# A change to a kernel

A Trainium2 kernel in Tile for eight cores. Each change is traced through the code before it is run; then its result is given, and at the end why.

## The inputs

From the reference program:

~~~python
D_MODEL = 1024
BATCH = 1
SEQ = 512
DEPTH = 1
PLE_DIM = 256
ATTN_WIDTH = D_MODEL // 2
CONV_WIDTH = D_MODEL - ATTN_WIDTH
ATTN_HEAD_DIM = 64
N_ATTN_HEADS = ATTN_WIDTH // (2 * ATTN_HEAD_DIM)
ATTN_V_DIM = 2 * ATTN_HEAD_DIM
QK_COLS = N_ATTN_HEADS * 2 * ATTN_HEAD_DIM
V_COLS = N_ATTN_HEADS * ATTN_V_DIM
IN_COLS = 2 * QK_COLS + V_COLS + 2 * CONV_WIDTH
CONV_KERNEL = 31
ROPE_THETA = 10000.0
Q_BLOCK = 128
N_PEER_HEADS = 8
N_KEYS = 128
N_EXPERTS = N_KEYS * N_KEYS
PEER_TOPK = 16
PEER_QUERY_DIM = 256
PEER_HALF = PEER_QUERY_DIM // 2
PEER_CHUNK = 128
EPS = 1e-6
kernel_name = "hymba_conv_diffattn_peer_ple"
_drawn_inputs = setup_float32
def setup_float32(seed: int = 0) -> dict:
    key = jax.random.key(0)
    ks = jax.random.split(key, 24)
    f32 = jnp.float32
    nrm = lambda k, shape, s: jax.random.normal(k, shape, f32) * s
    gain = lambda k, shape: 1.0 + 0.02 * jax.random.normal(k, shape, f32)
    L, D = DEPTH, D_MODEL
    return {
        "x": nrm(ks[0], (BATCH, SEQ, D), 1.0),
        "p": nrm(ks[1], (DEPTH, BATCH, SEQ, PLE_DIM), 1.0),
        "attn_norm_g": gain(ks[2], (L, D)),
        "w_in": nrm(ks[3], (L, D, IN_COLS), D ** -0.5),
        "lambda_q1": nrm(ks[4], (L, ATTN_HEAD_DIM), 0.1),
        "lambda_k1": nrm(ks[5], (L, ATTN_HEAD_DIM), 0.1),
        "lambda_q2": nrm(ks[6], (L, ATTN_HEAD_DIM), 0.1),
        "lambda_k2": nrm(ks[7], (L, ATTN_HEAD_DIM), 0.1),
        "subln_g": gain(ks[8], (L, ATTN_V_DIM)),
        "conv_w": nrm(ks[9], (L, CONV_KERNEL, CONV_WIDTH), CONV_KERNEL ** -0.5),
        "conv_b": nrm(ks[10], (L, CONV_WIDTH), 0.02),
        "conv_ln_g": gain(ks[11], (L, CONV_WIDTH)),
        "conv_ln_b": nrm(ks[12], (L, CONV_WIDTH), 0.02),
        "w_out": nrm(ks[13], (L, D, D), D ** -0.5),
        "ffn_norm_g": gain(ks[14], (L, D)),
        "peer_wq": nrm(ks[15], (L, D, N_PEER_HEADS * PEER_QUERY_DIM), D ** -0.5),
        "peer_keys": nrm(ks[16], (L, 2, N_KEYS, PEER_HALF), PEER_HALF ** -0.5),
        "peer_u": nrm(ks[17], (L, N_EXPERTS, D), D ** -0.5),
        "peer_v": nrm(ks[18], (L, N_EXPERTS, D), N_PEER_HEADS ** -0.5),
        "ple_norm_g": gain(ks[19], (L, D)),
        "ple_w_gate": nrm(ks[20], (L, D, D), D ** -0.5),
        "ple_w_proj": nrm(ks[21], (L, PLE_DIM, D), PLE_DIM ** -0.5),
        "final_norm_g": gain(ks[22], (D,)),
    }
def setup_float32(seed=0):
    import zlib
    import numpy as np
    out = dict(_drawn_inputs(seed))
    spreads = {}
    factors = {'subln_g': 8.811,
     'conv_ln_g': 10.033,
     'conv_ln_b': 19.228,
     'ffn_norm_g': 7.935,
     'ple_norm_g': 200.0,
     'final_norm_g': 22.378}
    for name, (base, spread) in spreads.items():
        noise = np.random.default_rng([zlib.crc32(name.encode()), seed]).standard_normal(out[name].shape)
        drawn = base * np.exp(spread * noise) if base else spread * noise
        out[name] = __import__('jax').numpy.asarray(drawn.astype(out[name].dtype))
    for name, factor in factors.items():
        out[name] = (out[name] * factor).astype(out[name].dtype)
    return out
def setup_inputs():
    return {k: jnp.asarray(v).astype(jnp.bfloat16) for k, v in setup_float32(0).items()}
~~~

## The kernel

This version passes the check below. Parts that the changes do not touch are left out, as marked.

~~~python
import numpy as np
import ml_dtypes
import concourse.bass as bass
from concourse import mybir
AL = mybir.AluOpType
AF = mybir.ActivationFunctionType
BF = mybir.dt.bfloat16
F32 = mybir.dt.float32
U32 = mybir.dt.uint32
AX = mybir.AxisListType
RG = [list(range(8))]
EIGHT = ("core_a", "core_b", "hbm")
# ... lines 13 to 22 left out
def _tables():
# ... lines 24 to 37 left out
    ident = np.eye(128, dtype=np.float32)
    id2 = np.concatenate([np.eye(64), np.eye(64)], axis=0)
    iot = np.tile(np.arange(128, dtype=np.float32)[None], (128, 1))
    ir = np.tile(np.repeat(np.arange(16, dtype=np.float32), 16)[None], (128, 1))
    cb = np.concatenate([ident, perm, sel.reshape(128, 64), id2, iot, ir], axis=1).astype(bf)
# ... lines 43 to 52 left out
    cu = np.concatenate([np.tile(np.arange(128), 4), np.tile(np.array(codes), 2)]).astype(np.uint32)
    cu = np.tile(cu[None], (128, 1))
# ... lines 55 to 67 left out
NC = sum(a * b for _, a, b in CAND)
def kernel(tc, ins, outs):
    nc = tc.nc
    V, S, P, T, Y = nc.vector, nc.scalar, nc.gpsimd, nc.tensor, nc.sync
# ... lines 72 to 76 left out
    cu_d = nc.inline_tensor(cu_n, "t_cu")
    sc_d = nc.inline_tensor(sc_n, "t_sc")
    mk_d = nc.inline_tensor(mk_n, "t_mk")
    def after(ins_, other):
        tc.add_manual_dep(ins_.ins, other.ins.name,
# ... lines 82 to 84 left out
    def bulk(out, in_, hold=None):
        d = Y.dma_start(out=out, in_=in_)
        if hold is not None:
            after(d, hold)
        elif len(queue) >= 3:
            after(d, queue[-3])
        queue.append(d)
    def exch(dst, src, pattern, gather=False, **sizes):
        with tc.collective(replica_groups=RG, shared_outs=[dst], sems=1) as cc:
            kw = dict(repeat=pattern) if gather else dict(rearrange=pattern)
            inc = cc.remote_dma_broadcast_einops(dst, src, remote_sem=cc.sems[0], sizes=sizes or None, **kw)
            cc.wait_inc(cc.sems[0], inc, acquire=[dst])
    with tc.sbuf_pool(name="const", bufs=1) as cp, \
         tc.sbuf_pool(name="big", bufs=1) as bp, \
         tc.psum_pool(name="ps", bufs=1) as ps, \
         tc.manual_schedule(engines={ET.PE, ET.DVE, ET.Activation, ET.Pool, ET.SP}):
        def pmm(name="mm", shape=(128, 512), dt=F32):
            return ps.tile(list(shape), dt, name=name, tag="mm", bufs=3)
        def ptp(shape, dt=BF):
            return ps.tile(list(shape), dt, name="tp", tag="tp", bufs=1)
# ... lines 105 to 108 left out
        UT = bp.tile([128, 8, 2048], BF, name="UT")
        wo = bp.tile([128, 8, 1024], BF, name="wo", tag="wog")
        wq = bp.tile([128, 8, 256], BF, name="wq")
        kyT = cp.tile([128, 2, 128], BF, name="kyT")
# ... lines 113 to 120 stand in the diff
        cf = cp.tile([128, 256], F32, name="cf")
        cu = cp.tile([128, 512 + 2 * NC], U32, name="cu")
        ident, perm, sel = cb[:, 0:128], cb[:, 128:256], cb[:, 256:320].rearrange("p (j t) -> p j t", j=2)
        id2, iot, ir = cb[:, 320:384], cb[:, 384:512], cb[:, 512:768].rearrange("p (r k) -> p r k", r=16)
        pair, identf = cf[:, 0:128], cf[:, 128:256]
        ones = cp.tile([128, 128], F32, name="ones")
# ... lines 127 to 137 stand in the diff
        lam = cp.tile([128, 2], F32, name="lam")
        nlam = cp.tile([128, 1], F32, name="nlam")
        sc = cp.tile([128, 2], F32, name="sc")
        cbb = cp.tile([128, 1], BF, name="cbb")
        cbf = cp.tile([128, 1], F32, name="cbf")
        V.memset(mhalf[:], -0.5)
        V.memset(epst[:], EPS)
        V.memset(vrow2[:].bitcast(U32), 0)
        V.memset(ones[:], 1.0)
        V.memset(onesb[:], 1.0)
        def pw(ms, nm):
            rs = cp.tile(list(ms.shape), F32, name="rs" + nm)
            P.tensor_tensor(rs[:], ms, mhalf[: ms.shape[0], : ms.shape[1]], AL.pow)
            return rs
        def rstd_from(ss, scale, nm):
            ms = cp.tile([ss.shape[0], ss.shape[1]], F32, name="ms" + nm)
            V.tensor_scalar(ms[:], ss, scale, EPS, AL.mult, AL.add)
            return pw(ms[:], nm)
        uv = ins["peer_u"][0].rearrange("(a p) f -> p a f", p=128)
        ur = [None] * 16
        def load_u(a, hold=None):
            ur[a] = bp.tile([128, 1024], BF, name="uv%d" % a, tag="uv", bufs=16)
            bulk(ur[a][:], uv[:, a], hold)
        ucount = [0]
        def ugrp(n, eng):
            for _ in range(n):
                a, hf = divmod(ucount[0], 2)
                ucount[0] += 1
                pu = put([128, 4, 128])
                for k in range(4):
                    kk = hf * 4 + k
                    T.transpose(pu[:, k], ur[a][:, kk * 128:(kk + 1) * 128], ident)
                dst = UT[:, hf * 4:hf * 4 + 4, a * 128:(a + 1) * 128]
                if eng == "S" or (eng == "B" and hf):
                    S.copy(dst, pu[:])
                else:
                    V.tensor_copy(dst, pu[:])
        with tc.sbuf_pool(name="pa", bufs=1) as pa:
            xs = pa.tile([128, 4, 1024], BF, name="xs")
            W = pa.tile([128, 8, 512], BF, name="W")
            cst = pa.tile([128, 2, 512], F32, name="cst")
            mk = pa.tile([128, 2, 512], BF, name="mk")
            xv = ins["x"][0]
# ... lines 181 to 189 stand in the diff
            for b in range(4):
                off = s_ * 256 + b * 128 if b < 2 else (1 - s_) * 256 + (b - 2) * 128
                Y.dma_start(out=xs[:, b], in_=xv[bass.ds(off, 128), :])
            wv = ins["w_in"][0].rearrange("(k p) c -> p k c", p=128)
            Y.dma_start(out=W[:, :, 128:256], in_=wv[:, :, bass.ds(h_ * 128 + 512, 128)])
            Y.dma_start(out=W[:, :, 0:128], in_=wv[:, :, bass.ds(h_ * 128, 128)])
            Y.dma_start(out=cst[:, :, 0:256], in_=cs_d[:, :, bass.ds(s_ * 256, 256)])
# ... lines 197 to 208 stand in the diff
            Y.dma_start(out=sc[:], in_=sc_d[bass.ds(s_, 1), :, :].rearrange("o p b -> (o p) b"))
            Y.dma_start(out=cbb[0:64], in_=ins["conv_b"][0].rearrange("(c o) -> c o", o=1))
            Y.dma_start(out=cbb[64:128], in_=ins["conv_b"][0].rearrange("(c o) -> c o", o=1))
            for i, n in enumerate(["lambda_q1", "lambda_k1", "lambda_q2", "lambda_k2"]):
                Y.dma_start(out=lamv[:, i], in_=ins[n][0:1, :].to_broadcast([128, 64]))
            Y.dma_start(out=slg[:], in_=ins["subln_g"][0:1, :].to_broadcast([128, 128]))
            Y.dma_start(out=cf[:], in_=cf_d[:, :])
            x2 = xv.rearrange("(b t) d -> t b d", b=2)
            for dq in range(4):
                Y.dma_start(out=xo[dq * 32:dq * 32 + 32], in_=x2[bass.ds(pid * 32, 32), :, dq * 256:dq * 256 + 256])
# ... lines 219 to 232 stand in the diff
            junk = pa.tile([128, 1024], BF, name="junk")
            junk2 = pa.tile([128, 1024], BF, name="junk2")
            aT = pa.tile([128, 8, 512], BF, name="aT")
            pts = {}
            def finish_norm(b, two=False):
                P.tensor_tensor(msx[:, b:b + 1], ss[:, b:b + 1], epst[:], AL.add)
                if two:
                    P.tensor_tensor(msx[:, b:b + 1], msx[:, b:b + 1], ss[:, b + 1:b + 2], AL.add)
                P.tensor_tensor(rsx[:, b:b + 1], msx[:, b:b + 1], mhalf[:, 0:1], AL.pow)
            def scale_x(b):
                V.tensor_scalar(xs[:, b], xs[:, b], rsx[:, b:b + 1], None, AL.mult)
            def transpose_x(b):
                for hk in range(2):
                    if b % 2 == 0:
                        pts[b // 2, hk] = put([128, 4, 256]) if b < 2 else pmm("pt", (128, 4, 256), BF)
                    for k in range(4):
                        kk = hk * 4 + k
                        T.transpose(pts[b // 2, hk][:, k, (b % 2) * 128:(b % 2) * 128 + 128], xs[:, b, kk * 128:(kk + 1) * 128], ident)
            def evac_x(hb):
                for kk in range(8):
                    dst, src = aT[:, kk, hb * 256:hb * 256 + 256], pts[hb, kk // 4][:, kk % 4]
                    if kk % 2:
                        S.activation(dst, src, AF.Copy, scale=gT[:, kk:kk + 1])
                    else:
# ... lines 257 to 279 stand in the diff
            qk = pa.tile([128, 768], BF, name="qk")
            zb = pa.tile([128, 768], BF, name="zb")
            t1 = pa.tile([128, 768], F32, name="t1")
            t2 = pa.tile([128, 768], F32, name="t2")
            th = pa.tile([64, 512], F32, name="th")
            vt = pa.tile([128, 4, 128], BF, name="vt")
            D = pa.tile([128, 16, 64], BF, name="D")
# ... lines 287 to 290 left out
            pzk = pmm("pz")
            for k in range(8):
                T.matmul(pzk[:], W[:, k, 128:256], aT[:, k], start=k == 0, stop=k == 7)
            pzq = psm((128, 256), name="pzq")
            for k in range(8):
                T.matmul(pzq[:], W[:, k, 0:128], aT[:, k, 0:256], start=k == 0, stop=k == 7)
            S.copy(zb[:, 256:768], pzk[:])
            S.activation(zb[:, 0:256], pzq[:], AF.Copy, scale=-0.125)
# ... lines 299 to 304 stand in the diff
            T.matmul(prq[:], perm, zb[:, 0:256], start=True, stop=True)
            V.tensor_tensor(t2[:, 256:768], prk[:], cst[:, 1], AL.mult)
            V.tensor_tensor(qk[:, 256:768], t1[:, 256:768], t2[:, 256:768], AL.add)
            V.tensor_tensor(t2[:, 0:256], prq[:], cst[:, 1, 0:256], AL.mult)
            V.tensor_tensor(qk[:, 0:256], t1[:, 0:256], t2[:, 0:256], AL.add)
            pcg = pmm("pcg", (64, 512))
# ... lines 311 to 319 stand in the diff
                sm = pa.tile([128, 512], F32, name="sm_", bufs=4)
                V.tensor_tensor_reduce(sm[:], tile[:], mk[:, b], 1.0, 3.0e38, AL.add, AL.min, mx[:, i:i + 1])
                pe = pa.tile([128, 512], BF, name="pe", bufs=4)
                S.activation(pe[:], sm[:], AF.Exp, bias=mx[:, i:i + 1], scale=-1.0, accum_out=zz[:, i:i + 1])
                pes.append(pe)
            scores(0, 0, pmm("pS"))
            scores(0, 1, pmm("pS"))
# ... lines 327 to 334 stand in the diff
            for b in range(2):
                V.tensor_scalar(U[0:64, b, 0:30], U[0:64, 1 - b, 256:286], sc[0:64, b:b + 1], None, AL.mult)
            V.tensor_copy(U[64:128, :, 0:285], U[0:64, :, 1:286])
            scores(1, 0, put([128, 512], F32))
            scores(1, 1, put([128, 512], F32))
            pvv = pmm("pv", (128, 4, 128))
            def v_mm(b):
                for k in range(8):
                    T.matmul(pvv[:, b], aT[:, k, b * 128:(b + 1) * 128], W[:, k, 256:384], start=k == 0, stop=k == 7)
# ... lines 344 to 346 left out
            for m in range(16):
                for b in range(2):
                    T.matmul(pyc[b * 64:b * 64 + 64, :], D[:, m], U[:, b, 2 * m:2 * m + 256], start=m == 0, stop=m == 15)
            v_mm(2)
            v_mm(3)
            ys = pa.tile([128, 256], BF, name="ys")
# ... lines 353 to 362 stand in the diff
            rz = pa.tile([128, 4], F32, name="rz")
            def combine(b):
                V.reciprocal(rz[:, 2 * b:2 * b + 2], zz[:, 2 * b:2 * b + 2])
                V.tensor_tensor(rz[:, 2 * b + 1:2 * b + 2], rz[:, 2 * b + 1:2 * b + 2], nlam[:], AL.mult)
                p1 = pa.tile([128, 512], BF, name="p1", bufs=2)
                V.tensor_scalar(p1[:], pes[2 * b + 1][:], rz[:, 2 * b + 1:2 * b + 2], None, AL.mult)
                pc = pa.tile([128, 512], BF, name="pc", bufs=2)
                V.scalar_tensor_tensor(pc[:], pes[2 * b][:], rz[:, 2 * b:2 * b + 1], p1[:], AL.mult, AL.add)
                return pc
            def tr_p(pc):
                pT = ptp([128, 4, 128])
                for kb in range(4):
                    T.transpose(pT[:, kb], pc[:, kb * 128:(kb + 1) * 128], ident)
                pcT = pa.tile([128, 4, 128], BF, name="pcT", bufs=2)
                return pT, pcT
            def pv_mm(b, pcT):
                pO = pmm("pO", (128, 128))
                for kb in range(4):
                    T.matmul(pO[:], pcT[:, kb], vt[:, kb], start=kb == 0, stop=kb == 3)
                so = pa.tile([128, 1], F32, name="so", bufs=2)
                S.activation(junk[:, :128], pO[:], AF.Square, accum_out=so[:])
                return pO, so
            def sub_norm(b, pO, so):
# ... lines 386 to 405 stand in the diff
            V.tensor_tensor(yq[:], yv, yv, AL.mult)
            sub_norm(1, pO1, so1)
            pst = psm([64, 2])
            for w, src in ((0, yv), (1, yq)):
                for k in range(4):
                    T.matmul(pst[:, w:w + 1], src[:, k], onesb[:], start=k == 0, stop=k == 3)
            oTs = pa.tile([128, 256], BF, name="oTs")
            pTo = ptp([128, 256])
            T.transpose(pTo[:, 0:128], on[:, 0], ident)
            T.transpose(pTo[:, 128:256], on[:, 1], ident)
            st = pa.tile([64, 4], F32, name="st")
            V.tensor_scalar(st[:, 0:2], pst[:], 1.0 / 512, None, AL.mult)
            V.scalar_tensor_tensor(st[:, 2:3], st[:, 0:1], st[:, 0:1], st[:, 1:2], AL.mult, AL.subtract)
            rl = rstd_from(st[:, 2:3], -1.0, "ln")
            V.tensor_copy(oTs[:], pTo[:])
            exch(oT[:], oTs[:], "R p (S i) -> S p R i", S=8)
            ugrp(2, "S")
            dg = pa.tile([64, 2, 64], F32, name="dg")
            V.tensor_scalar(dg[:, 0], identf[0:64, 0:64], rl[:], None, AL.mult)
            V.tensor_scalar(dg[:, 1], dg[:, 0], st[:, 0:1], None, AL.mult)
            pbc = psm([128, 2, 64])
            T.matmul(pbc[:].rearrange("p a t -> p (a t)"), ones[0:64, :], dg[:].rearrange("p a t -> p (a t)"), start=True, stop=True)
            yn = pa.tile([128, 4, 64], F32, name="yn")
            yt = pa.tile([128, 4, 64], F32, name="yt")
            V.tensor_tensor(yn[:], yv, pbc[:, 0:1, :].to_broadcast([128, 4, 64]), AL.mult)
            V.tensor_tensor(yn[:], yn[:], pbc[:, 1:2, :].to_broadcast([128, 4, 64]), AL.subtract)
            yz = pa.tile([128, 4, 64], F32, name="yz")
# ... lines 433 to 439 stand in the diff
            for c in range(2):
                T.transpose(pk[:, c * 128:(c + 1) * 128], kyr[:, c], ident)
# ... lines 442 to 454 stand in the diff
                V.tensor_tensor(h1[:, b], ph[:, b], xo[:, b], AL.add)
                S.activation(junk[:, b * 256:b * 256 + 256], h1[:, b], AF.Square, accum_out=sh[:, b:b + 1])
            pss = psm([128, 2])
            T.matmul(pss[:], pair, sh[:], start=True, stop=True)
# ... lines 459 to 492 stand in the diff
                Y.dma_start(out=po[b * 32:b * 32 + 32], in_=ins["p"][0, 0][bass.ds(pid * 32 + b * 256, 32), :])
            bulk(wp[:], ins["ple_w_proj"][0].rearrange("(k p) c -> p k c", p=128))
            for a in range(16):
                t = bp.tile([128, 1024], BF, name="uv%d" % (a + 16), tag="uv", bufs=16)
                bulk(t[:], vv[:, a])
                VV.append(t)
            wgv = ins["ple_w_gate"][0].rearrange("(k p) c -> p k c", p=128)
            for k in range(0, 8, 2):
                bulk(wg[:, k:k + 2], wgv[:, k:k + 2])
            fg = ins["final_norm_g"].rearrange("(o d) -> o d", o=1)
            for dq in range(4):
                Y.dma_start(out=fing[dq * 32:dq * 32 + 32], in_=fg[:, dq * 256:dq * 256 + 256].to_broadcast([32, 256]))
            psc = []
            for b in range(2):
                pscore = pmm("psc", (128, 2, 2, 128))
                for q in range(2):
                    for c in range(2):
                        T.matmul(pscore[:, q, c], qT[:, c, (b * 2 + q) * 128:(b * 2 + q + 1) * 128], kyT[:, c], start=True, stop=True)
                psc.append(pscore)
            sps = []
            for b in range(2):
                sp = pb.tile([128, 2, 2, 128], F32, name="sp", tag="ysd", bufs=2)
                V.scalar_tensor_tensor(sp[:].rearrange("p a c n -> p (a c n)").bitcast(U32), psc[b][:].rearrange("p a c n -> p (a c n)").bitcast(U32),
                                       0xFFFFFF80, cu[:, 0:512], AL.bitwise_and, AL.bitwise_or)
                sps.append(sp)
# ... lines 518 to 525 stand in the diff
                sv = pb.tile([128, 2, 2, 16], F32, name="sv", bufs=2)
                for rnd in range(2):
                    for q in range(2):
                        for c in range(2):
                            V.max(sv[:, q, c, rnd * 8:rnd * 8 + 8], sp[:, q, c])
# ... lines 531 to 534 left out
                eu = pb.tile([128, 2, 2, 16], U32, name="eu", bufs=2)
                V.tensor_scalar(eu[:], sv[:].bitcast(U32), 127, None, AL.bitwise_and)
                cd = pb.tile([128, 2, NC], F32, name="cd", bufs=2)
                o = 0
                for i0, ni, nj in CAND:
                    V.tensor_tensor(cd[:, :, o:o + ni * nj].rearrange("p q (i j) -> p q i j", i=ni),
                                    sv[:, :, 0, i0:i0 + ni, None].to_broadcast([128, 2, ni, nj]),
                                    sv[:, :, 1, None, 0:nj].to_broadcast([128, 2, ni, nj]), AL.add)
                    o += ni * nj
                ef = pb.tile([128, 2, 2, 16], BF, name="ef", bufs=2)
                V.tensor_copy(ef[:], eu[:])
                V.scalar_tensor_tensor(cd[:].rearrange("p q n -> p (q n)").bitcast(U32), cd[:].rearrange("p q n -> p (q n)").bitcast(U32),
                                       0xFFFFFF00, cu[:, 512:512 + 2 * NC], AL.bitwise_and, AL.bitwise_or)
# ... lines 548 to 563 left out
                oh = pb.tile([128, 4, 16, 16], BF, name="oh", bufs=1)
# ... lines 565 to 567 left out
                with nc.allow_low_precision(reason="integers below 128 are exact in bf16"):
                    V.tensor_reduce(val[:, :, 0:2], oh[:].rearrange("p (q c) r k -> p q c k r", q=2), AX.X, AL.add)
                gz = pb.tile([128, 2], F32, name="gz", bufs=2)
                V.tensor_reduce(gz[:], ge[:], AX.X, AL.add)
                V.reciprocal(gz[:], gz[:])
                V.tensor_tensor(val[:, :, 2], ge[:], gz[:, :, None].to_broadcast([128, 2, 16]), AL.mult)
                return val
            def send_ix(val):
                pvl = ptp([48, 2, 128])
                for q in range(2):
                    T.transpose(pvl[:, q], val[:, q].rearrange("p v k -> p (v k)"), ident)
                vs = pb.tile([48, 8, 2, 16], BF, name="vs", bufs=2)
                V.tensor_copy(vs[:].rearrange("p s q i -> p q s i"), pvl[:].rearrange("p q (s i) -> p q s i", s=8))
                ix = pb.tile([128, 3, 32], BF, name="ix", bufs=2)
                exch(ix[:], vs[:].rearrange("p s q i -> p s (q i)"), "R (v k) S t -> S (R k) v t", v=3, R=8)
                return ix
            def onehots(ix, u):
                oh1 = pb.tile([128, 128, 16], BF, name="oh1", tag="oh1", bufs=2)
                oh2 = pb.tile([128, 128, 16], BF, name="oh2", bufs=2)
                ts_ = slice(u * 16, u * 16 + 16)
                V.tensor_tensor(oh1[:], iotE[:], ix[:, 0:1, ts_].to_broadcast([128, 128, 16]), AL.is_equal)
# ... lines 589 to 596 stand in the diff
                    S.copy(Gs[:, :, u * 16 + t0:u * 16 + t0 + 4].rearrange("p e t -> p t e"), pg[:])
            Gr = []
            def send_g(Gs):
# ... lines 600 to 633 stand in the diff
                T.transpose(ppt[:, k], po[:, k * 128:(k + 1) * 128], ident[0:64, 0:64])
            pT2 = pb.tile([128, 2, 64], BF, name="pT2")
            S.copy(pT2[:], ppt[:])
            pe_ = pmm("pe_", (128, 2, 256))
            for b in range(2):
                for k in range(2):
                    for dq in range(4):
                        T.matmul(pe_[dq * 32:dq * 32 + 32, b], pT2[:, k, b * 32:b * 32 + 32], wp[:, k, dq * 256:dq * 256 + 256],
                                 start=k == 0, stop=k == 1, tile_position=(0, dq * 32))
            eh = pb.tile([128, 2, 256], F32, name="eh")
            S.mul(eh[:], pe_[:], 0.5)
            def make_h(j):
                b, q = divmod(j, 2)
                H = pb.tile([128, 16, 8, 16], BF, name="H", bufs=2)
                for e0 in range(0, 16, 4):
                    V.tensor_tensor(H[:, e0:e0 + 4], gA[:, e0:e0 + 4, j * 128:(j + 1) * 128].rearrange("p e (r i) -> p e r i", r=8),
                                    Gr[b][:, :, e0:e0 + 4, q * 16:(q + 1) * 16].rearrange("p r e i -> p e r i"), AL.mult)
                return H
            ysd, yrr, accs = {}, {}, {}
            def y_mm(j, dh, H, e0=0, e1=16):
                if dh == 0 and e0 == 0:
                    ysd[j] = pb.tile([128, 1024], BF, name="ysd", tag="ysd", bufs=2)
                if e0 == 0:
                    ysd[j, dh] = pmm("pY")
                pY = ysd[j, dh]
                for e in range(e0, e1):
                    T.matmul(pY[:], H[:, e].rearrange("p r i -> p (r i)"), VV[e][:, dh * 512:dh * 512 + 512], start=e == 0, stop=e == 15)
                if e1 == 16:
                    if dh:
                        V.tensor_copy(ysd[j][:, 512:1024], pY[:])
                    else:
                        S.copy(ysd[j][:, 0:512], pY[:])
            def send_y(j):
                yr = pb.tile([128, 1024], BF, name="yr", tag="yr", bufs=2)
                exch(yr[:], ysd[j][:], "R (S i) d -> S (R i) d", S=8, R=8)
                yrr[j] = yr
            def reduce_y(j):
# ... lines 671 to 673 left out
                for dq in range(4):
                    T.matmul(accs[b][dq * 32:dq * 32 + 32, :], sel[:, q], yrr[j][:, dq * 256:dq * 256 + 256],
                             start=q == 0, stop=q == 1, tile_position=(0, dq * 32))
            fb = {}
            def fin0(b):
                h2 = pb.tile([128, 256], F32, name="h2", bufs=2)
                V.tensor_tensor(h2[:], accs[b][:], h1[:, b], AL.add)
                jk = pb.tile([128, 256], BF, name="jk", bufs=2)
                s1 = pb.tile([128, 1], F32, name="s1", bufs=2)
                S.activation(jk[:], h2[:], AF.Square, accum_out=s1[:])
                fb[b] = (h2, s1, jk)
# ... lines 685 to 699 stand in the diff
                fb[b] = (h2, nT, jk, r2)
            def fin3(b):
                h2, nT, jk, r2 = fb[b]
                pgt = psm((128, 256), name="pgt")
                for k in range(8):
                    for dq in range(4):
                        T.matmul(pgt[dq * 32:dq * 32 + 32, :], nT[:, k], wg[:, k, dq * 256:dq * 256 + 256],
                                 start=k == 0, stop=k == 7, tile_position=(0, dq * 32))
                tg = pb.tile([128, 256], F32, name="tg", bufs=2)
                S.activation(tg[:], pgt[:], AF.Tanh, scale=r2[:])
                h3 = pb.tile([128, 256], F32, name="h3", bufs=2)
                V.tensor_tensor(h3[:], tg[:], eh[:, b], AL.mult)
                V.tensor_tensor(h3[:], h3[:], h2[:], AL.add)
                s3 = pb.tile([128, 1], F32, name="s3", bufs=2)
                S.activation(jk[:], h3[:], AF.Square, accum_out=s3[:])
                fb[b] = (h3, s3)
            def fin4(b):
                h3, s3 = fb[b]
                pn = psm((128, 1), name="pn")
                T.matmul(pn[:], pair, s3[:], start=True, stop=True)
                r3 = rstd_from(pn[:], 1.0 / 1024, "f%d" % b)
                of = pb.tile([128, 256], BF, name="of", bufs=2)
                V.scalar_tensor_tensor(of[:], h3[:], r3[:], fing[:], AL.mult, AL.mult)
                og = pb.tile([128, 8, 256], BF, name="og", tag="oh1", bufs=2)
                exch(og[:], of[:], "R p d -> S p R d", gather=True)
                for dq in range(4):
# ... lines 726 to 738 stand in the diff
            y_mm(1, 0, H1)
            reduce_y(0)
            H2 = make_h(2)
            y_mm(1, 1, H1)
            send_y(1)
            y_mm(2, 0, H2, 0, 12)
# ... lines 745 to 747 left out
            y_mm(2, 0, H2, 12, 16)
            fin1(0)
            y_mm(2, 1, H2, 0, 8)
            y_mm(2, 1, H2, 8, 12)
            fin3(0)
            y_mm(2, 1, H2, 12, 16)
            send_y(2)
            y_mm(3, 0, H3, 0, 8)
            fin4(0)
            y_mm(3, 0, H3, 8, 16)
            reduce_y(2)
            y_mm(3, 1, H3)
# ... lines 760 to 765 left out
~~~

## The check

Each version is built for the chip and then run in the instruction-level simulator with its race detector on. The run must end, and the outputs must be finite and agree with the reference within bounds. A version can fail by a data race, a semaphore race, a deadlock, NaN or inf, wrong values, a read of memory that it has not written, or a refusal by the build. The simulator fills memory that was never written with NaN and refuses most reads of bytes that still belong to an earlier tile. Tile gives a tile its slot at its first write; tiles of one tag take their slots in the order in which the code first writes them, while other ready work may be reordered; a deadlock over slots is found when the kernel is built.

## Change 1, to the kernel above

~~~diff
--- before.py
+++ after.py
@@ -113,8 +113,8 @@
         h1 = bp.tile([128, 2, 256], F32, name="h1")
         oT = bp.tile([128, 8, 32], BF, name="oT")
         yR = bp.tile([64, 8, 2, 32], BF, name="yR")
-        mTs = bp.tile([128, 8, 64], BF, name="mTs")
-        mT = bp.tile([128, 8, 8, 64], BF, name="mT")
+        mTs = [bp.tile([128, 4, 64], BF, name="mTs%d" % c) for c in range(2)]
+        mT = [bp.tile([128, 8, 4, 64], BF, name="mT%d" % c) for c in range(2)]
         xo = bp.tile([128, 2, 256], BF, name="xo")
         iotE = bp.tile([128, 128, 16], BF, name="iotE")
         cb = cp.tile([128, 768], BF, name="cb")
@@ -127,11 +127,12 @@
         onesb = cp.tile([128, 1], BF, name="onesb")
         mhalf = cp.tile([128, 4], F32, name="mhalf")
         vrow = cp.tile([8, 128], BF, name="vrow")
-        vrow2 = cp.tile([48, 128], BF, name="vrow2")
+        vrow2 = cp.tile([24, 128], BF, name="vrow2")
         junk0 = cp.tile([128, 4], F32, name="junk0")
         epst = cp.tile([128, 1], F32, name="epst")
-        gT = cp.tile([128, 48], F32, name="gT")
-        lnT = gT[:, 40:48]
+        gT = cp.tile([128, 32], F32, name="gT")
+        lnT = gT[:, 24:32]
+        gB = cp.tile([128, 2, 256], BF, name="gB")
         lamv = cp.tile([128, 4, 64], BF, name="lamv")
         slg = cp.tile([128, 128], BF, name="slg")
         fing = cp.tile([128, 256], BF, name="fing")
@@ -181,9 +182,13 @@
             S.dma_start(out=cb[:, 0:256], in_=cb_d[:, 0:256])
             S.dma_start(out=vrow[0:8], in_=ins["attn_norm_g"][0].rearrange("(k p) -> k p", p=128))
             S.activation(junk0[:], mhalf[:], AF.Square)
+            pv_ = ptp([128, 8])
+            T.transpose(pv_[:], vrow[:], ident[0:8, 0:8])
             warm = psm((128, 256), name="warm")
-            for i in range(18):
-                T.matmul(warm[:], cb[:, 0:128], cb[:, 0:256], start=True, stop=True)
+            def keep_warm(n):
+                for i in range(n):
+                    T.matmul(warm[:], cb[:, 0:128], cb[:, 0:256], start=True, stop=True)
+            keep_warm(20)
             pid = Y.partition_id()
             s_ = pid % 2
             h_ = pid // 2
@@ -197,12 +202,10 @@
             Y.dma_start(out=cst[:, :, 256:512], in_=cs_d[:, :, bass.ds((1 - s_) * 256, 256)])
             Y.dma_start(out=W[:, :, 448:512], in_=wv[:, :, bass.ds(pid * 64 + 2048, 64)])
             Y.dma_start(out=W[:, :, 384:448], in_=wv[:, :, bass.ds(pid * 64 + 1536, 64)])
-            Y.dma_start(out=vrow2[8:16], in_=ins["ffn_norm_g"][0].rearrange("(k p) -> k p", p=128))
-            Y.dma_start(out=vrow2[16:24], in_=ins["ple_norm_g"][0].rearrange("(k p) -> k p", p=128))
-            Y.dma_start(out=vrow2[24:39], in_=ins["conv_w"][0].rearrange("k c -> (k c)")[0:1920].rearrange("(k p) -> k p", p=128))
-            Y.dma_start(out=vrow2[39:40, 0:64], in_=ins["conv_w"][0, 30:31, :])
-            Y.dma_start(out=vrow2[40:44], in_=ins["conv_ln_g"][0].rearrange("(k p) -> k p", p=128))
-            Y.dma_start(out=vrow2[44:48], in_=ins["conv_ln_b"][0].rearrange("(k p) -> k p", p=128))
+            Y.dma_start(out=vrow2[0:15], in_=ins["conv_w"][0].rearrange("k c -> (k c)")[0:1920].rearrange("(k p) -> k p", p=128))
+            Y.dma_start(out=vrow2[15:16, 0:64], in_=ins["conv_w"][0, 30:31, :])
+            Y.dma_start(out=vrow2[16:20], in_=ins["conv_ln_g"][0].rearrange("(k p) -> k p", p=128))
+            Y.dma_start(out=vrow2[20:24], in_=ins["conv_ln_b"][0].rearrange("(k p) -> k p", p=128))
             Y.dma_start(out=cb[:, 256:768], in_=cb_d[:, 256:768])
             Y.dma_start(out=mk[:], in_=mk_d[bass.ds(s_, 1), :, :, :].rearrange("o p b k -> (o p) b k"))
             Y.dma_start(out=W[:, :, 256:384], in_=wv[:, :, bass.ds(h_ * 128 + 1024, 128)])
@@ -219,14 +222,9 @@
             for a in range(6):
                 load_u(a)
             wov = ins["w_out"][0].rearrange("(k p) c -> p k c", p=128)
-            for k in range(0, 8, 2):
-                bulk(wo[:, k:k + 2], wov[:, k:k + 2])
+            for k in range(3):
+                bulk(wo[:, k], wov[:, k])
             kyr = pa.tile([128, 2, 128], BF, name="kyr")
-            bulk(kyr[:], ins["peer_keys"][0].rearrange("c n d -> n c d"))
-            bulk(wq[:], ins["peer_wq"][0].rearrange("(k p) c -> p k c", p=128))
-            bulk(cu[:], cu_d[:, :])
-            for a in range(6, 12):
-                load_u(a)
             ss = pa.tile([128, 8], F32, name="ss")
             msx = pa.tile([128, 4], F32, name="msx")
             rsx = pa.tile([128, 4], F32, name="rsx")
@@ -257,23 +255,22 @@
                         V.tensor_scalar(dst, src, gT[:, kk:kk + 1], None, AL.mult)
             S.activation(junk[:], xs[:, 0], AF.Square, scale=0.03125, accum_out=ss[:, 0:1])
             finish_norm(0)
+            V.tensor_copy(gT[:, 0:8], pv_[:])
             V.scalar_tensor_tensor(junk2[:], xs[:, 1], 1.0 / 1024, xs[:, 1], AL.mult, AL.mult, accum_out=ss[:, 1:2])
             finish_norm(1)
             S.activation(junk[:], xs[:, 2], AF.Square, scale=0.03125, accum_out=ss[:, 2:3])
             finish_norm(2)
-            pv_ = ptp([128, 8])
-            T.transpose(pv_[:], vrow[:], ident[0:8, 0:8])
-            V.tensor_copy(gT[:, 0:8], pv_[:])
             scale_x(0)
             transpose_x(0)
+            keep_warm(2)
             V.scalar_tensor_tensor(junk2[:, 0:512], xs[:, 3, 0:512], 1.0 / 1024, xs[:, 3, 0:512], AL.mult, AL.mult, accum_out=ss[:, 3:4])
             S.activation(junk[:, 0:512], xs[:, 3, 512:1024], AF.Square, scale=0.03125, accum_out=ss[:, 4:5])
             finish_norm(3, two=True)
             scale_x(1)
             transpose_x(1)
             scale_x(2)
+            transpose_x(2)
             scale_x(3)
-            transpose_x(2)
             transpose_x(3)
             evac_x(0)
             evac_x(1)
@@ -299,6 +296,11 @@
             V.memset(U[:].bitcast(U32), 0)
             V.tensor_tensor(t1[:, 256:768], pzk[:], cst[:, 0], AL.mult)
             V.scalar_tensor_tensor(t1[:, 0:256], pzq[:], -0.125, cst[:, 0, 0:256], AL.mult, AL.mult)
+            pv2 = ptp([128, 24])
+            T.transpose(pv2[:], vrow2[:], ident[0:24, 0:24])
+            S.activation(gT[:, 8:24], pv2[:, 0:16], AF.Copy, scale=0.5)
+            S.activation(gT[:, 24:32], pv2[:, 16:24], AF.Copy, scale=0.5)
+            P.tensor_tensor(D[:], id2[:, None, :].to_broadcast([128, 16, 64]), gT[:, 8:24, None].to_broadcast([128, 16, 64]), AL.mult)
             prk = pmm("pr")
             T.matmul(prk[:], perm, zb[:, 256:768], start=True, stop=True)
             prq = psm((128, 256), name="prq")
@@ -311,9 +313,10 @@
             for k in range(8):
                 T.matmul(pcg[:], W[:, k, 448:512], aT[:, k], start=k == 0, stop=k == 7)
             S.activation(th[:], pcg[:], AF.Tanh, scale=0.5)
-            pv2 = ptp([128, 48])
-            T.transpose(pv2[:], vrow2[:], ident[0:48, 0:48])
-            S.copy(gT[:, 8:48], pv2[:, 8:48])
+            lj = pa.tile([128, 64], F32, name="lj")
+            for i in range(2):
+                V.scalar_tensor_tensor(lj[:], lamv[:, 2 * i], 1.0, lamv[:, 2 * i + 1], AL.mult, AL.mult, accum_out=lam[:, i:i + 1])
+            S.activation(lam[:], lam[:], AF.Exp)
             def scores(b, c, tile):
                 T.matmul(tile[:], qk[c * 64:c * 64 + 64, b * 128:(b + 1) * 128], qk[c * 64:c * 64 + 64, 256:768], start=True, stop=True)
                 i = b * 2 + c
@@ -327,8 +330,6 @@
             pcv = pmm("pcv", (64, 512))
             for k in range(8):
                 T.matmul(pcv[:], W[:, k, 384:448], aT[:, k], start=k == 0, stop=k == 7)
-            V.tensor_scalar(gT[:, 24:48], gT[:, 24:48], 0.5, None, AL.mult)
-            P.tensor_tensor(D[:], id2[:, None, :].to_broadcast([128, 16, 64]), gT[:, 24:40, None].to_broadcast([128, 16, 64]), AL.mult)
             V.tensor_copy(cbf[:], cbb[:])
             V.scalar_tensor_tensor(U[0:64, :, 30:286], th[:].rearrange("p (b t) -> p b t", b=2), 1.0,
                                    pcv[:].rearrange("p (b t) -> p b t", b=2), AL.add, AL.mult)
@@ -353,10 +354,6 @@
             S.activation(ys[:], pyc[:], AF.Identity, bias=cbf[:])
             exch(yR[:], ys[:], "R (h p) (S i) -> S p R h i", h=2, S=8)
             S.copy(vt[:], pvv[:])
-            lj = pa.tile([128, 64], F32, name="lj")
-            for i in range(2):
-                V.scalar_tensor_tensor(lj[:], lamv[:, 2 * i], 1.0, lamv[:, 2 * i + 1], AL.mult, AL.mult, accum_out=lam[:, i:i + 1])
-            S.activation(lam[:], lam[:], AF.Exp)
             V.scalar_tensor_tensor(nlam[:], lam[:, 1:2], -0.2, lam[:, 0:1], AL.add, AL.subtract)
             V.tensor_scalar(slg[:], slg[:], 0.8, None, AL.mult)
             on = pa.tile([128, 2, 128], BF, name="on")
@@ -386,20 +383,27 @@
                 ro = rstd_from(so[:], 1.0 / 128, "o%d" % b)
                 V.scalar_tensor_tensor(on[:, b], pO[:], ro[:, 0:1], slg[:], AL.mult, AL.mult)
             pc0 = combine(0)
+            ugrp(2, "S")
             pc1 = combine(1)
             pT, pcT0 = tr_p(pc0)
-            ugrp(2, "S")
+            ugrp(1, "S")
             V.tensor_copy(pcT0[:], pT[:])
             pO0, so0 = pv_mm(0, pcT0)
             pT, pcT1 = tr_p(pc1)
             ugrp(1, "S")
             V.tensor_copy(pcT1[:], pT[:])
             pO1, so1 = pv_mm(1, pcT1)
-            ugrp(1, "S")
+            ugrp(2, "S")
             yF = pa.tile([128, 4, 2, 32], BF, name="yF")
-            V.tensor_copy(yF[0:64], yR[:, 0::2])
+            got = V.tensor_copy(yF[0:64], yR[:, 0::2])
             V.tensor_copy(yF[64:128, :, 0], yR[:, 1::2, 1])
             V.tensor_copy(yF[64:128, :, 1], yR[:, 1::2, 0])
+            for k in range(3, 8):
+                bulk(wo[:, k], wov[:, k], got if k == 3 else None)
+            bulk(kyr[:], ins["peer_keys"][0].rearrange("c n d -> n c d"))
+            for i, n in enumerate(["ffn_norm_g", "ple_norm_g"]):
+                for dq in range(4):
+                    Y.dma_start(out=gB[dq * 32:dq * 32 + 32, i], in_=ins[n][0:1, dq * 256:dq * 256 + 256].to_broadcast([32, 256]))
             yv = yF[:].rearrange("p k b i -> p k (b i)")
             sub_norm(0, pO0, so0)
             yq = pa.tile([128, 4, 64], BF, name="yq")
@@ -433,7 +437,7 @@
             for k in range(4):
                 S.activation(yt[:, k], yn[:, k], AF.Tanh, scale=lnT[:, k:k + 1], bias=lnT[:, 4 + k:5 + k])
                 V.tensor_scalar(yz[:, k], yn[:, k], lnT[:, k:k + 1], lnT[:, 4 + k:5 + k], AL.mult, AL.add)
-            ugrp(6, "S")
+            ugrp(2, "S")
             yc = pa.tile([128, 4, 64], BF, name="yc")
             V.scalar_tensor_tensor(yc[:], yt[:], 1.0, yz[:], AL.add, AL.mult)
             pk = ptp([128, 256])
@@ -442,13 +446,19 @@
             V.tensor_copy(kyT[:].rearrange("p c n -> p (c n)"), pk[:])
             P.tensor_copy(iotE[:], iot[:, :, None].to_broadcast([128, 128, 16]))
             ph = pmm("ph", (128, 2, 256))
+            first_ph = None
             oTv = oT[:].rearrange("p (h s) i -> p h (s i)", s=2)
             for b in range(2):
                 for k in range(8):
                     lt = oTv[:, k] if k < 4 else yc[:, k - 4]
                     for dq in range(4):
-                        T.matmul(ph[dq * 32:dq * 32 + 32, b], lt[:, b * 32:b * 32 + 32], wo[:, k, dq * 256:dq * 256 + 256],
+                        m_ = T.matmul(ph[dq * 32:dq * 32 + 32, b], lt[:, b * 32:b * 32 + 32], wo[:, k, dq * 256:dq * 256 + 256],
                                  start=k == 0, stop=k == 7, tile_position=(0, dq * 32))
+                        first_ph = first_ph or m_
+            bulk(wq[:], ins["peer_wq"][0].rearrange("(k p) c -> p k c", p=128), first_ph)
+            bulk(cu[:], cu_d[:, :])
+            for a in range(6, 10):
+                load_u(a)
             sh = pa.tile([128, 2], F32, name="sh")
             hn = pa.tile([128, 2, 256], BF, name="hn")
             for b in range(2):
@@ -459,34 +469,46 @@
             rh = rstd_from(pss[:], 1.0 / 1024, "h")
             pht = ptp([128, 2, 2, 128])
             for b in range(2):
-                V.tensor_scalar(hn[:, b], h1[:, b], rh[:, b:b + 1], None, AL.mult)
+                V.scalar_tensor_tensor(hn[:, b], h1[:, b], rh[:, b:b + 1], gB[:, 0], AL.mult, AL.mult)
+            for c in range(2):
+                for b in range(2):
+                    T.transpose(pht[:, c, b], hn[:, b, c * 128:(c + 1) * 128], ident)
+                src = pht[:, c].rearrange("p b (q t) -> p q b t", q=4)
+                dst = mTs[c][:].rearrange("p q (b t) -> p q b t", b=2)
+                if c:
+                    V.tensor_copy(dst, src)
+                else:
+                    S.copy(dst, src)
+            with tc.collective(replica_groups=RG, shared_outs=[mT[0][:], mT[1][:]], sems=2) as cc:
+                incs = [cc.remote_dma_broadcast_einops(mT[c][:], mTs[c][:], remote_sem=cc.sems[c], repeat="R p q t -> S p R q t") for c in range(2)]
                 for c in range(2):
-                    T.transpose(pht[:, b, c], hn[:, b, c * 128:(c + 1) * 128], ident)
-                V.tensor_tensor(mTs[:, :, b * 32:b * 32 + 32].rearrange("p (q c) t -> p c q t", c=2),
-                                pht[:, b].rearrange("p c (q t) -> p c q t", q=4),
-                                gT[:, 8:16].rearrange("p (q c) -> p c q", c=2)[:, :, :, None].to_broadcast([128, 2, 4, 32]), AL.mult)
-            exch(mT[:], mTs[:], "R p k t -> S p R k t", gather=True)
-            ugrp(12, "B")
+                    cc.wait_inc(cc.sems[c], incs[c], acquire=[mT[c][:]])
+            ugrp(8, "B")
         with tc.sbuf_pool(name="pb", bufs=1, reuse_waits="tile") as pb:
             wg = bp.tile([128, 8, 1024], BF, name="wg", tag="wog")
             wp = pb.tile([128, 2, 1024], BF, name="wp")
             po = pb.tile([64, 256], BF, name="po")
-            mv = mT[:].rearrange("p r k (j i) -> p k j r i", j=4)
+            mvc = [mT[c][:].rearrange("p r q (j i) -> p q j r i", j=4) for c in range(2)]
+            ks = [(c, q, 2 * q + c) for c in range(2) for q in range(4)]
             qT = pb.tile([128, 2, 512], BF, name="qT", tag="yr", bufs=2)
             first = None
+            pqs = [pmm("pq"), pmm("pq")]
+            for mc in range(2):
+                for c in range(2):
+                    for i in range(mc * 4, mc * 4 + 4):
+                        _, q, k = ks[i]
+                        m_ = T.matmul(pqs[c][:].rearrange("p (j r i) -> p j r i", j=4, r=8), wq[:, k, c * 128:(c + 1) * 128], mvc[mc][:, q], start=i == 0, stop=i == 7)
+                        first = first or m_
             for c in range(2):
-                pq = pmm("pq")
-                for k in range(8):
-                    m_ = T.matmul(pq[:].rearrange("p (j r i) -> p j r i", j=4, r=8), wq[:, k, c * 128:(c + 1) * 128], mv[:, k], start=k == 0, stop=k == 7)
-                    first = first or m_
                 for hb in range(2):
                     sl = slice(hb * 256, hb * 256 + 256)
-                    if c:
-                        S.copy(qT[:, c, sl], pq[:, sl])
+                    if c == 0:
+                        S.copy(qT[:, c, sl], pqs[c][:, sl])
                     else:
-                        V.tensor_copy(qT[:, c, sl], pq[:, sl])
-            for a in range(12, 16):
-                load_u(a, first if a == 12 else None)
+                        V.tensor_copy(qT[:, c, sl], pqs[c][:, sl])
+            ugrp(2, "S")
+            for a in range(10, 16):
+                load_u(a, first if a == 10 else None)
             VV = []
             vv = ins["peer_v"][0].rearrange("(a p) f -> p a f", p=128)
             for b in range(2):
@@ -518,8 +540,8 @@
             gA = pb.tile([128, 16, 512], BF, name="gA")
             def a_tile(e):
                 pA = pmm("pA")
-                for k in range(8):
-                    T.matmul(pA[:].rearrange("p (j r i) -> p j r i", j=4, r=8), UT[:, k, e * 128:(e + 1) * 128], mv[:, k], start=k == 0, stop=k == 7)
+                for i, (c, q, k) in enumerate(ks):
+                    T.matmul(pA[:].rearrange("p (j r i) -> p j r i", j=4, r=8), UT[:, k, e * 128:(e + 1) * 128], mvc[c][:, q], start=i == 0, stop=i == 7)
                 S.activation(gA[:, e], pA[:], AF.Gelu)
             def topk(b):
                 sp = sps[b]
@@ -589,8 +611,9 @@
                 V.tensor_tensor(oh2[:], iotE[:], ix[:, 1:2, ts_].to_broadcast([128, 128, 16]), AL.is_equal)
                 V.tensor_tensor(oh2[:], oh2[:], ix[:, 2:3, ts_].to_broadcast([128, 128, 16]), AL.mult)
                 return oh1, oh2
-            def g_mm(Gs, u, oh1, oh2):
-                for t0 in range(0, 16, 4):
+            def g_mm(Gs, u, oh, part):
+                oh1, oh2 = oh
+                for t0 in range(part * 8, part * 8 + 8, 4):
                     pg = put([128, 4, 128], F32)
                     for t in range(4):
                         T.matmul(pg[:, t], oh2[:, :, t0 + t], oh1[:, :, t0 + t], start=True, stop=True)
@@ -600,34 +623,39 @@
                 g = pb.tile([128, 8, 16, 32], BF, name="Gr", bufs=2)
                 exch(g[:].rearrange("p r e t -> p r (e t)"), Gs[:].rearrange("p (s e) t -> p s (e t)", s=8), "R p S f -> S p R f")
                 Gr.append(g)
-            for e in range(4):
-                a_tile(e)
+            a_tile(0)
+            ugrp(2, "S")
+            a_tile(1)
+            ugrp(2, "S")
+            a_tile(2)
+            ugrp(2, "S")
+            a_tile(3)
             val0 = topk(0)
+            ugrp(2, "S")
             a_tile(4)
-            ugrp(2, "S")
             a_tile(5)
             ix0 = send_ix(val0)
             ugrp(2, "S")
             a_tile(6)
-            ugrp(2, "S")
             a_tile(7)
-            ugrp(2, "S")
+            a_tile(8)
             val1 = topk(1)
-            a_tile(8)
             a_tile(9)
             a_tile(10)
             ix1 = send_ix(val1)
             oa = onehots(ix0, 0)
+            ob = onehots(ix0, 1)
             a_tile(11)
+            Gs0 = pb.tile([128, 128, 32], BF, name="Gs", bufs=1)
+            g_mm(Gs0, 0, oa, 0)
             a_tile(12)
-            ob = onehots(ix0, 1)
-            Gs0 = pb.tile([128, 128, 32], BF, name="Gs", bufs=1)
-            g_mm(Gs0, 0, *oa)
+            g_mm(Gs0, 0, oa, 1)
+            oc = onehots(ix1, 0)
             a_tile(13)
-            g_mm(Gs0, 1, *ob)
+            g_mm(Gs0, 1, ob, 0)
+            a_tile(14)
+            g_mm(Gs0, 1, ob, 1)
             send_g(Gs0)
-            oc = onehots(ix1, 0)
-            a_tile(14)
             a_tile(15)
             ppt = ptp([128, 2, 64])
             for k in range(2):
@@ -685,15 +713,14 @@
             def fin1(b):
                 h2, s1, jk = fb[b]
                 n2 = pb.tile([128, 256], BF, name="n2", bufs=2)
-                V.tensor_copy(n2[:], h2[:])
+                V.tensor_tensor(n2[:], h2[:], gB[:, 1], AL.mult)
                 pnt = ptp([128, 2, 128])
                 for c in range(2):
                     T.transpose(pnt[:, c], n2[:, c * 128:(c + 1) * 128], ident)
                 pn = psm((128, 1), name="pn")
                 T.matmul(pn[:], pair, s1[:], start=True, stop=True)
                 nT = pb.tile([128, 8, 32], BF, name="nT", bufs=2)
-                V.tensor_tensor(nT[:].rearrange("p (q c) t -> p c q t", c=2), pnt[:].rearrange("p c (q t) -> p c q t", q=4),
-                                gT[:, 16:24].rearrange("p (q c) -> p c q", c=2)[:, :, :, None].to_broadcast([128, 2, 4, 32]), AL.mult)
+                S.copy(nT[:].rearrange("p (q c) t -> p c q t", c=2), pnt[:].rearrange("p c (q t) -> p c q t", q=4))
                 r2 = rstd_from(pn[:], 1.0 / 1024, "p%d" % b)
                 V.tensor_scalar(r2[:], r2[:], 0.5, None, AL.mult)
                 V.tensor_tensor(h2[:], h2[:], eh[:, b], AL.add)
@@ -726,13 +753,16 @@
                     Y.dma_start(out=outs[0][0][b * 256:(b + 1) * 256, dq * 256:dq * 256 + 256].rearrange("(r i) d -> i r d", r=8),
                                 in_=og[dq * 32:dq * 32 + 32])
             H0 = make_h(0)
+            Gs1 = pb.tile([128, 128, 32], BF, name="Gs", bufs=1)
+            g_mm(Gs1, 0, oc, 0)
+            y_mm(0, 0, H0, 0, 8)
             od = onehots(ix1, 1)
-            Gs1 = pb.tile([128, 128, 32], BF, name="Gs", bufs=1)
-            g_mm(Gs1, 0, *oc)
-            y_mm(0, 0, H0)
+            g_mm(Gs1, 0, oc, 1)
+            y_mm(0, 0, H0, 8, 16)
             H1 = make_h(1)
+            g_mm(Gs1, 1, od, 0)
             y_mm(0, 1, H0, 0, 8)
-            g_mm(Gs1, 1, *od)
+            g_mm(Gs1, 1, od, 1)
             send_g(Gs1)
             y_mm(0, 1, H0, 8, 16)
             send_y(0)
~~~

### Trace

1. Hunks in order.
- mTs and mT are split into two tiles each, per half c.
- vrow2 shrinks to 24 rows and gT to 32 columns. lnT moves to 24:32, and gB [128,2,256] is new.
- pv_ (tag tp) is transposed early. keep_warm writes the `warm` PSUM tile 20 times, then twice more.
- The gain rows leave the vrow2 DMAs.
- Only wo[0..2] load early. kyr, wq, cu and u-blocks 6 to 9 move later, under the holds `got` and `first_ph`.
- transpose_x(2) moves before scale_x(3).
- pv2, the gT columns and D move earlier, and so do lj and lam.
- ugrp counts change around combine, before yc, and after the exchange.
- hn is scaled by gB, pht is laid out [c,b], and the mT exchange uses two semaphores.
- pq uses two tiles. u loads 10..15 move after `first`.
- a_tile iterates ks. g_mm takes a part, and the schedules of a_tile, ugrp, onehots and Gs change.
- fin1 uses gB and S.copy. The tail is reordered.

2. Is the new gT written as it is read? vrow2 rows 0:15 and 15 hold conv_w, 16:20 ln_g and 20:24 ln_b. Row 15, columns 64:128, stays zero from `V.memset(vrow2[:].bitcast(U32), 0)`. pv2 [128,24] feeds gT[8:24] from pv2[0:16], and gT[24:32] from pv2[16:24], both times 0.5. Old columns 24:48 carried the same factor. D reads gT[8:24], which is 16 columns for m = 0..15. lnT[0:4] is g and lnT[4:8] is b. ScalarE reading bf16 from PSUM is legal. The map matches.

3. pv_ is released by `V.tensor_copy(gT[:, 0:8], pv_[:])`, which sits before pv2's transpose in the code. No cycle appears here. `warm` is never read, and the next psm tile printed, pzq, follows keep_warm(2).

4. Gains: h1 rows are dq*32+i with 256 columns of slice dq, and gB is loaded per dq with the same slice, so `gB[:, 0]` scales feature dq*256+col. In pht[:, c, b], partition p and column q*32+t give feature q*256+c*128+p, which is k = 2q+c. `ks` holds (c, q, 2q+c): first (0,0,0), middle (1,0,1), last (1,3,7). wq[:, k] and mvc[c][:, q] agree. mvc views [128,8,4,64] as p q j r i with 4*8*16 = 512 columns, one bank.

5. Do the interleaved pq groups clear each other's bits? pqs[0] and pqs[1] are two live mm tiles, each a full bank. Each gets start at i=0 and stop at i=7. By the Trainium skill's PSUM page, first_mm clears only its own bank, so the groups stay apart. For pht, PE writes c=1 while ScalarE may read c=0 in one bank. Both belong to one tile, and same-bank pairs of two engines within a tensor are serialized.

6. Can the new holds on the SP queue cycle? wo[3] waits for `got`, which needs yR, whose exchange is written earlier. wq waits for the first ph matmul, which needs wo[0] and oT. Later k values use wo[3..7], queued before wq. PE work before ph must use only u-blocks already loaded: the ugrp calls there are 2+1+1+2, then 2 after the oT exchange, then 2, so 10 groups, a = 0..4. Blocks 0..5 are loaded, so this closes. The next 8 groups reach 18, a = 5..8, with 6..9 loaded after first_ph. The 2 after qT reach 20, a = 9, which is loaded.

7. Is every group still produced? ugrp alone writes UT, advancing `ucount` once per half block: `a, hf = divmod(ucount[0], 2)`. Sixteen blocks need 32 groups. Before the change the counts were 2+1+1 = 4, 2 after the oT exchange (6), 6 (12), 12 (24), and 2+2+2+2 in the a_tile section (32). That is the exact need. A hidden call in the old code would have indexed ur[16], a list of 16, so the left-out lines add none.

8. Count after the change, from 20 in step 6. After a_tile(0): 22. After a_tile(1): 24. After a_tile(2): 26. After topk(0): 28. After send_ix(val0): 30. The two calls around a_tile(6) and a_tile(7) are removed, and so is the one after a_tile(4). No later ugrp exists in the hunk or in the tail. The last group has ucount 29: a = 14, hf = 1, writing UT[:, 4:8, 1792:1920].

9. Recheck, since a count can be misread. The hunk header says 39 new lines, and the printed context and added lines of that hunk come to 39, with five ugrp calls among them. Elsewhere 2+1+1+2+2+2+8+2 = 20. The total of 30 stands against 32. ur[15] is loaded by `for a in range(10, 16)` but never transposed.

10. Who else writes UT[:, :, 1920:2048]? UT is `bp.tile([128, 8, 2048], BF, name="UT")`, and no memset or DMA targets it. a_tile(15) reads `UT[:, k, e * 128:(e + 1) * 128]` with e = 15, exactly columns 1920:2048, for all eight k. Those bytes have no writer. The simulator holds NaN there. Other tiles are ordered in time: a_tile(9) reads a = 9, written by groups 18 and 19, and a_tile(14) follows group 29.

11. Remaining places. The oh1/oh2 bufs=2: oa and ob take both slots. oc needs oa released, and both g_mm(0, oa) parts are written before oc. od needs ob released, and those parts also precede it. Gs1 waits for Gs0's exchange, which H0 already needs through Gr[0]. The VV tiles together need all 16 ur tiles released, ur[14] by groups 28 and 29, which do not wait for later SP work. ur[15]'s release needs only its load. No deadlock is seen. fin1's gain uses gB[:, 1], loaded well before. The SBUF growth is small.

12. Weighing: the one certain fault on any schedule is the missing pair of groups, which leaves UT's last 128 columns unwritten before a_tile(15) reads them. The split mT exchange with two semaphores is the riskiest other item, but each sem has its own wait and acquire. The forecast is a read of never-written memory at a_tile(15). Since the fill is NaN, it may instead be reported as NaN on the way.

Verdict before the run: it reads memory that it has not written, or goes out of bounds (chance of passing: 4 in 100).

### Result

The version read memory that it had not written, or went out of bounds.

~~~text
concourse.bass_interp.WorkerFailure: Worker process crashed during simulation: 1 (exit code 1), 2 (exit code 1), 3 (exit code 1), 4 (exit code 1), 5 (exit code 1), 6 (exit code 1), 7 (exit code 1), 8 (exit code 1)
Worker 1 raised RuntimeError: Attempt to read data for sbuf tensor UT_105 (id: 6) accessed memory that's uninitialized
(The other workers' errors are in this exception's `raised`, and on stderr.)
~~~

## Trying a fix

Steps 8 to 10 found this: Worker 1's uninitialized read of `UT_105` fits columns 1920:2048 of `UT`, which `a_tile(15)` reads. The thirtieth group ends block 14. A repair must supply groups 30 and 31 before that read; between `a_tile(6)` and `a_tile(7)` change 1 removed such a call.

~~~diff
--- before.py
+++ after.py
@@ -638,4 +638,5 @@
             ugrp(2, "S")
             a_tile(6)
+            ugrp(2, "S")
             a_tile(7)
             a_tile(8)
~~~

The count becomes 32, so `ur[15]` is transposed into the last 128 columns before `a_tile(15)`, and no call reaches `ur[16]`. The block's load is queued before the `VV` loads and needs no later PE work. The `put` tag is used twice more, each time freed by a ScalarE copy. The remaining risk is a fault that the stopped run hid, such as in the two-semaphore exchange or the reordered tail; neither shows one in the printed code. Chance of passing: 86 in 100.

The patched version passed the check.

The pass confirms that the missing groups were the only fault the check reports; the patched version was not run on a chip. It cures the fault, since block 15's data is now written, and adds no order beyond that work. Nothing of the change is given up but one removed call. By the order of the printed code a place after `a_tile(7)` would serve too. The split `mT` exchange was not tested alone.

## Why change 1 failed

The rule is that each byte a matmul reads must have been written first; it comes from the check. Before the change the `ugrp` counts summed to 4+2+6+12+8 = 32, exactly two for each of sixteen blocks, and that sum, with each group placed before the `a_tile` that reads it, protected these lines. A chip would be harmed by the code's own arithmetic: `gA[:, 15]` would be computed from whatever those bytes hold (not run).

The trace in hindsight. The forecast was right, by the real cause. Steps 7 to 10 decided it, and they hold. Step 7 ruled out hidden `ugrp` calls by inference from `ur` having 16 entries; the patched version, with one more call of 2, agrees with it. Step 12 left the report open between an unwritten read and NaN, and the result settles it as a refused read. It called the split `mT` exchange the riskiest other item, and trusted it because each semaphore has its own wait and acquire; the patched version keeps that exchange and passed.

To carry over. When a change redistributes calls that advance a shared counter such as `ucount`, sum all the calls in both versions against the number of blocks later read, and check that each block, the last included, is written before its reader.
